# A change to a kernel

A Trainium2 kernel in raw Bass. Each change is traced through the code before it is run; then its result is given, and at the end why.

## The inputs

From the reference program:

~~~python
D_MODEL = 1024
BATCH = 1
SEQ = 256
DEPTH = 2
D_FF = 2816
NORM_EPS = 1e-6
LRU_WIDTH = 512
LRU_HEADS = 8
LRU_HEAD_DIM = LRU_WIDTH // LRU_HEADS
LRU_CONV_WIDTH = 4
LRU_C = 8.0
MLA_HEADS = 8
QK_NOPE_DIM = 64
QK_ROPE_DIM = 32
V_HEAD_DIM = 64
Q_LORA_RANK = 384
KV_LORA_RANK = 256
ROPE_THETA = 10000.0
Q_BLOCK = 128
CONV_CH = 512
CONV_WIDTH = 31
N_BRANCH = 3
IN_A = 2 * LRU_WIDTH
IN_B = Q_LORA_RANK + KV_LORA_RANK + QK_ROPE_DIM
IN_C = 2 * CONV_CH
IN_G = N_BRANCH * D_MODEL
D_IN = IN_A + IN_B + IN_C + IN_G
MAX_POS_OFFSET = 4096
HEAD_DIM = 64
FOX_HEADS = 4
NSA_HEADS = 8
NSA_KV_GROUPS = 2
DIL_HEADS = 4
MIX_WIDTH = (FOX_HEADS + NSA_HEADS + DIL_HEADS) * HEAD_DIM
DIL_PATTERNS = ((128, 1), (512, 4), (2048, 16))
ROPE_THETA_2 = 500000.0
ROPE_DIM = HEAD_DIM // 4
CMP_BLOCK = 32
CMP_STRIDE = 16
CMP_HIDDEN = 4 * HEAD_DIM
SEL_BLOCK = 64
SEL_TOPK = 16
NSA_WINDOW = 512
CONV_WIDTH_2 = 3
RMS_EPS = 1e-6
NEG_INF = -1e30
FORCE_SCORE = 1e9
N_IN = sum(IN_SPLITS)
def setup_inputs(seed=0):
    out = dict(first_inputs(seed))
    for name, value in second_inputs(seed + 1).items():
        if name != "x":
            out[name + "_2"] = value
    return out
def setup_inputs(seed=0):
    import zlib
    import numpy as np
    out = dict(_drawn_inputs(seed))
    spreads = {}
    factors = {'ffn1_norm': 3.328,
     'lru_b_gate': 32.303,
     'q_norm': 8.0,
     'kv_norm': 5.043,
     'conv_ln_g': 2.842,
     'ffn2_norm': 3.959,
     'b_nsa_gate_2': 8.0,
     'cmp_pos_k_2': 4.987,
     'conv_b_2': 4.937,
     'conv_ln_b': 5.925,
     'conv_b_out': 3.657}
    for name, (base, spread) in spreads.items():
        noise = np.random.default_rng([zlib.crc32(name.encode()), seed]).standard_normal(out[name].shape)
        drawn = base * np.exp(spread * noise) if base else spread * noise
        out[name] = __import__('jax').numpy.asarray(drawn.astype(out[name].dtype))
    for name, factor in factors.items():
        out[name] = (out[name] * factor).astype(out[name].dtype)
    return out
~~~

## The kernel

This version passes the check below. Parts that the changes do not touch are left out, as marked.

~~~python
import concourse.bass as bass
from concourse import mybir
from contextlib import ExitStack
import numpy as np
F32 = mybir.dt.float32
F32R = mybir.dt.float32r
I32 = mybir.dt.int32
ACT = mybir.ActivationFunctionType
ALU = mybir.AluOpType
AX = mybir.AxisListType
T = 256
P = 128
D = 1024
KT = D // P
# ... lines 15 to 33 left out
UNIT_ORDER1 = ([("pa", i) for i in range(4)]
# ... lines 35 to 37 left out
               + [("O", i) for i in range(5)])
UNIT_BLOCKS1 = dict(pa=16, pb=16, lr=8, pc=16, uq=12, uk=16, A=12, B=12, C=12, O=16)
MIX1_UNITS = [8 if u in (("O", 3), ("O", 4)) else UNIT_BLOCKS1[u[0]] for u in UNIT_ORDER1]
UNITS1 = FFN_UNITS + MIX1_UNITS + FFN_UNITS
PARTED1 = [dict(lr=0, uq=0, uk=0, A=8, B=8, C=8).get(u[0], n) for u, n in zip(UNIT_ORDER1, MIX1_UNITS)]
# ... lines 43 to 60 left out
def first_steps():
# ... lines 62 to 66 left out
    for u in range(8):
        s.append(("A", u))
        if u and u % 2 == 0:
            s.append(("V", u // 2 - 1))
# ... lines 71 to 73 left out
    s.append(("V", 3))
# ... lines 75 to 85 left out
    return s + [("O", i) for i in range(5)]
# ... lines 87 to 91 left out
FREER = dict(pb="a", pc="v", pa="a", stat_lat="a", uq="v", uk="a", uv="a", lr="a", li="a", S="v", T="a", V="a",
             A="v", C="a", B="v", O="v", stat_mu="v", stat_ln="a", stat="a", up="v", down="v") | {("pa", 0): "v", ("pa", 1): "v"}
FIXED_BANK = dict(stat_lat=7, stat_mu=7, stat_ln=7, stat=7, T=6, V=7)
class Groups:
    def __init__(self, steps, freer=FREER, fixed=FIXED_BANK):
        self.mark, self.bank, self.freer = {}, {}, {}
        marks = 0
# ... lines 99 to 105 stand in the diff
                self.mark[g] = marks
                continue
            if kind.startswith("up"):
# ... lines 109 to 114 left out
            elif kind == "cmp":
# ... lines 116 to 126 left out
            self.before[g] = last.get(bank)
            if who is None:
                continue
# ... lines 130 to 132 left out
        self.marks, self.last = marks, last
class Signal:
    def __init__(self, sem, per, ahead=0):
        self.sem, self.per, self.ahead = sem, per, ahead
    def __call__(self, layer, n):
        return self.sem, layer * self.per + (self.ahead * self.per + n)
def layer_steps1():
    ffn = lambda w: [(f"up{w}", j) for j in range(FT)] + [(f"down{w}", t) for t in range(KT)]
    return [("stat", 0)] + ffn(0) + [("stat", 1)] + STEPS1 + [("stat", 2)] + ffn(1)
def used_marks1(mark):
    out = [mark["up0", j] for j in range(FT)]
    out += [mark["down0", t] - 1 + half for t in range(KT) for half in range(2)]
    last = {("lr", 0): ("li", 1), ("uq", 0): ("uq", 1), ("uq", 2): ("uq", 3), ("uk", 0): ("uv", 1)}
    out += [mark[last.get(u, u)] for u in UNIT_ORDER1]
# ... lines 147 to 150 left out
FOX_HEADS, NSA_HEADS, DIL_HEADS, HD = 4, 8, 4, 64
GROUPS = 2
ATTN_SCALE = HD ** -0.5
CMP_BLOCK, CMP_STRIDE = 32, 16
N_CMP = (T - CMP_BLOCK) // CMP_STRIDE + 1
SLOT = 16
# ... lines 157 to 160 left out
KC, VC, NQ, KS, KW, FQ, FK, DQ, DK, FGATE = 0, 1, 2, 6, 7, 8, 10, 12, 14, 16
F_TILES = [(2 * i, 2 * i + 1) for i in range(8)] + [(16,)]
ROTATED = {0: (KC,), 1: (2, 3), 2: (4, 5), 3: (KS, KW), 6: (12, 13), 7: (14, 15)}
PAIRS2 = [(kind, i) for i in range(4) for kind in ("sel", "win")] + [("fox", 0), ("fox", 1), ("dil", 0), ("dil", 1)]
NPAIR = len(PAIRS2)
NSA_LAST = 8
LAST_OF_TILE = {m for m in range(NSA_LAST) if m % 2} | set(range(NSA_LAST, NPAIR))
O2_TILE = dict(fox=0, sel=2, win=2, dil=6)
# ... lines 169 to 186 stand in the diff
    s = MIX2_FIRST + [("SS", 0)]
    for m in range(NPAIR + 1):
# ... lines 189 to 196 stand in the diff
    s = list(MIX2_FIRST)
# ... lines 198 to 233 stand in the diff
UNIT_BLOCKS2 = dict(f=16, va=16, vb=4 * VB_COLS // P, ca=16, cmp=16, O=16)
UNITS2 = [8 if u == ("f", 8) else UNIT_BLOCKS2[u[0]] for u in UNIT_ORDER2] + FFN_UNITS
FFN2_AT = len(UNIT_ORDER2)
UNIT_OF2 = {u: n for n, u in enumerate(UNIT_ORDER2)}
def layer_steps2():
    return (STEPS2[:2] + [("stat", 0)] + STEPS2[2:] + [("stat", 1)] + [("up0", j) for j in range(2)] + [("stat", 2)] + [("up0", j) for j in range(2, FT)]
            + [("down0", t) for t in range(KT)] + [("stat", 3)])
def used_marks2(mark):
    both = {("va", 0): ("va", 1), ("vb", 0): ("vb", 1)}
    out = [mark[both.get(u, u)] for u in UNIT_ORDER2]
# ... lines 244 to 247 left out
CONST2, NCONST2 = columns([("perm", P), ("dil", 384), ("pick", FOX_HEADS * P), ("cmp_bias", 2 * SLOT), ("cmp_keep", 2 * SLOT),
# ... lines 249 to 254 left out
def build(nc, io):
    with ExitStack() as ctx:
# ... lines 257 to 320 left out
        with ExitStack() as phase:
# ... lines 322 to 326 left out
            h1 = sbuf("h1", [P, 4, 2 * SLOT], F32, phase)
            h_rep = sbuf("h_rep", [P, 2, 4, 2 * SLOT], F32, phase)
            k_cmp = sbuf("k_cmp", [P, 2 * SLOT], F32, phase)
# ... lines 330 to 332 left out
            p_cmp = sbuf("p_cmp", [P, 2 * NSA_HEADS, SLOT], F32, phase)
# ... lines 334 to 339 left out
        with ExitStack() as phase:
            feat = sbuf("feat", [P, 17, T], F32, phase)
            sbuf("offset_win", [P, 32], F32, phase)
            win = sbuf("win", [P, WIN], F32, phase)
# ... lines 344 to 349 left out
        banks = [ctx.enter_context(nc.psum_tensor(f"bank{b}", [P, 512], F32)) for b in range(4)]
        scores2 = ctx.enter_context(nc.psum_tensor("scores2", [P, 2, 512], F32))
        banks += [scores2[:, e] for e in range(2)]
        banks += [ctx.enter_context(nc.psum_tensor(f"bank{b}", [P, 512], F32)) for b in (6, 7)]
# ... lines 354 to 363 left out
        class Work:
# ... lines 365 to 380 left out
            def wait_banks_free(self, pe, layer, groups, taken=()):
                latest = {}
                for group in taken:
                    who, n = self.g.freer[group]
                    latest[who] = max(latest.get(who, n), n)
                for group in groups:
# ... lines 387 to 389 left out
                    latest[who] = max(latest.get(who, -10 ** 9), n - (self.freed[who].per if wrapped else 0))
# ... lines 391 to 455 left out
        work2 = Work("2", layer_steps2(), FREER2, FIXED_BANK2)
# ... lines 457 to 465 left out
        rotated = signal("rotated", 6)
        win_cleared = signal("win_cleared", 1)
        win_copied = signal("win_copied", 1)
# ... lines 469 to 481 left out
        max2_ready = signal("max2_ready", NPAIR)
        exp2_ready = signal("exp2_ready", NPAIR)
        sums2_ready = signal("sums2_ready", NPAIR)
        probs2_ready = signal("probs2_ready", 2 * NPAIR)
# ... lines 486 to 507 left out
        def load_unit(sp, s, src, more=0):
# ... lines 509 to 511 left out
            sp.dma_start(raw[:, s % RAW_SLOTS, 0:n], src).then_inc(stream.raw_full[s % RAW_SLOTS].sem, 16)
        def split_hi(act, s, more=0, half=0):
# ... lines 514 to 519 left out
            if parted:
                last = act.activation(w_hi[:, s % SPLIT_SLOTS, 0:parted], raw[:, s % RAW_SLOTS, 0:parted], ACT.Copy)
            if parted < n:
                count = (n - parted) // P
                cut = LAT_BLOCKS if unit_kind(s) == ("uq", 2) else count
                last = act.activation(whole_part(s, 0, cut), raw[:, s % RAW_SLOTS, parted:parted + cut * P], ACT.Copy)
                if cut < count:
                    last = act.activation(whole_part(s, cut, count - cut), raw[:, s % RAW_SLOTS, parted + cut * P:n], ACT.Copy)
            last.then_inc(stream.hi_ready.sem, 1)
        def split_hi_part(act, s, half):
# ... lines 530 to 534 left out
            act.activation(w_hi[:, s % SPLIT_SLOTS, at], raw[:, s % RAW_SLOTS, at],
                           ACT.Copy).then_inc(stream.hi_ready.sem if half else half_hi_ready.sem, 1)
# ... lines 537 to 570 left out
        def first_products(pe, nm, work, l, m, groups, stat, alone=0):
# ... lines 572 to 582 left out
            stat()
            for n, (out, s, half) in enumerate(outs):
# ... lines 585 to 592 left out
        def by_tiles(pe, work, l, groups, tile_ready, tile_used=None, stat_after=None, stat=None, alone=0):
            outs = [(work.out(g)[:, half * T:half * T + T], s, half) for g, s in groups for half in range(2)]
            order = [(k, outs[2 * n:2 * n + 2]) for n in range(2) for k in range(alone)] + [(k, outs) for k in range(alone, KT)]
            for k, some in order:
# ... lines 597 to 609 left out
                if k == stat_after and some[-1] == outs[-1]:
                    stat()
# ... lines 612 to 619 left out
        def norm_pe(pe, work, nm, l, n, tokens=False):
            pe.wait_ge(*nm.sq_summed(l, KT * n + KT))
            pe.wait_ge(*work.bank_free(l, ("stat", n)))
            bank = work.out(("stat", n))
# ... lines 624 to 632 left out
        def square_sums_pe(pe, work, nm, l, n, tiles):
            if tiles[0] == 0:
                pe.wait_ge(*work.bank_free(l, ("stat", n)))
            for t in tiles:
                pe.wait_ge(*nm.sq_ready(l, KT * n + t + 1))
                last = pe.matmul(work.out(("stat", n))[:, 0:T], ones, sq[:, t % 2], start=t == 0, stop=t == KT - 1)
                last.then_inc(nm.sq_summed.sem, 1)
        def norm_act_root(act, work, nm, l, n, into, width=T, loaded=False):
            if not loaded:
                act.preload_act_table_set(LOG_EXP)
            act.wait_ge(*work.done(l, ("stat", n)))
            act.activation(into[:, 0:width], work.out(("stat", n))[:, 0:width], ACT.Ln, scale=1.0 / D, bias=eps_col)
            act.drain().then_inc(work.freed_sem(("stat", n)), 1)
# ... lines 646 to 672 left out
        def square(act, nm, l, k, src, parity):
            act.wait_ge(*nm.sq_summed(l, k - 2))
            act.activation(sq[:, parity], src, ACT.Square).then_inc(nm.sq_ready.sem, 1)
# ... lines 676 to 766 left out
        def ffn_act(act, l, w, at, then, split):
            up, down, work = f"up{w}", f"down{w}", work1
            def gated(j, more, parity, split_next):
# ... lines 770 to 773 left out
                act.activation(hid_hi[:, more + j], hid[:, parity], ACT.Copy).then_inc(hid_hi_ready.sem, 1)
# ... lines 775 to 855 left out
        def load_loop(sp, src, at, count, skip=0):
# ... lines 857 to 917 left out
        def mixer1_pe(pe, l):
# ... lines 919 to 924 left out
            for kind, i in STEPS1[3:]:
# ... lines 926 to 945 left out
                if kind == "S":
# ... lines 947 to 951 left out
                    continue
                if kind == "T":
                    transpose_pe(pe, work, l, g, probs_ready(l, i + 1), probs1, i % 2)
                    continue
                if kind == "V":
# ... lines 957 to 965 left out
                    continue
                if kind == "Cg":
# ... lines 968 to 971 left out
                    continue
# ... lines 973 to 997 left out
                elif kind in ("A", "C", "B"):
                    for k in range(KT if kind != "C" else 0):
                        product(pe, out[:, 0:T], s, k, h_hi[:, k], h_lo[:, k], k == 0, k == KT - 1)
                    if i == 0:
                        pe.wait_ge(*(ya_made(l, 1) if kind == "A" else cv_made(l, 1) if kind == "C" else work.taken(l, ("V", 3))))
                    for k in range(4):
                        y = dict(A=xa, B=o1, C=conv)[kind][:, k]
                        last = whole_product(pe, out[:, T:2 * T], s, k, y, k == 0, k == 3)
                elif kind == "O":
# ... lines 1007 to 1017 left out
        def mixer1_act(act, l, split):
            work, at1 = work1, LAYER1_AT[l] + MIX1_AT
            for kind, i in EVAC1:
# ... lines 1021 to 1027 left out
                if kind == "pb":
                    act.wait_ge(*work.done(l, g))
                    for half in range(2):
                        t, src = 2 * i + half, out[:, half * T:half * T + T]
                        if t < 5:
                            act.activation(scr[:, t], src, ACT.Square, bias=col("b_pb", t))
                            last = act.activation(lat[:, t], src, ACT.Identity, bias=col("b_pb", t))
                        else:
                            last = act.activation(key_pe[64:P], src[64:P], ACT.Identity, bias=col("b_pb", 5, rows=slice(64, P)))
# ... lines 1037 to 1065 left out
                elif kind == "uq":
                    if i == 0:
                        act.wait_ge(*key_turned(l, 1))
                        act.activation(k1[64:P], key_pe[64:P].unsqueeze(1).to_broadcast([64, QKV_HEADS, T]),
                                       ACT.Copy).then_inc(key_rope_ready.sem, 1)
                    act.wait_ge(*work.done(l, g))
                    act.activation(q1[0:64, 2 * i:2 * i + 2], out[0:64, :].rearrange("p (h t) -> p h t", h=2),
                                   ACT.Copy).then_inc(q_nope_ready.sem, 1)
                elif kind == "uk":
                    act.wait_ge(*work.done(l, g))
                    for e in range(2):
                        last = act.activation(k1[0:64, 4 * i + e:4 * i + 4:2],
                                              out[64 * e:64 * e + 64, :].rearrange("p (h t) -> p h t", h=2), ACT.Copy)
                    last.then_inc(work.freed_sem(g), 1)
                elif kind == "uv":
                    act.wait_ge(*work.done(l, g))
                    act.activation(v1[:, i], out[:, :], ACT.Copy).then_inc(work.freed_sem(g), 1)
# ... lines 1083 to 1109 left out
                elif kind == "T":
                    act.wait_ge(*work.done(l, g))
                    if i >= 2:
                        act.wait_ge(*work.done(l, ("V", i // 2 - 1)))
                    act.activation(probs_t1[:, i % 2, :], out[:, 0:384], ACT.Copy).then_inc(work.freed_sem(g), 1)
                    if i + 2 >= QKV_HEADS:
                        split.until(at1 + UNIT_OF["A", i] + AHEAD)
                elif kind == "V":
                    act.wait_ge(*work.done(l, g))
                    act.activation(o1[:, i], out[:, 0:T], ACT.Copy).then_inc(work.freed_sem(g), 1)
                elif kind in ("A", "B", "C"):
# ... lines 1121 to 1126 left out
                    if kind == "C":
                        act.activation(y_b[:, i % 2], out[:, T:2 * T], ACT.Identity,
                                       bias=col("b_pw", i)).then_inc(work.freed_sem(g), 1)
                        if i == KT - 3:
                            split.until(at1 + UNIT_OF["O", 1])
                        for j in due(i, KT):
                            act.wait_ge(*merge_step(l, 2 * KT + j + 1))
                            act.activation(m_hi[:, j], merged[:, j], ACT.Copy).then_inc(m_hi_ready.sem, 1)
                        if i == KT - 1:
                            split.until(at1 + UNIT_OF["O", 2])
# ... lines 1137 to 1154 left out
                elif kind == "O":
# ... lines 1156 to 1191 left out
        def mixer1_dve(dve, l, split):
# ... lines 1193 to 1214 left out
            for kind, i in EVAC1:
# ... lines 1216 to 1314 left out
                elif kind in ("A", "B", "C"):
                    if kind == "A":
# ... lines 1317 to 1323 left out
                        continue
# ... lines 1325 to 1336 left out
                    if kind == "C":
                        for j in due(i, KT):
                            low_merged(j)
                        if i == KT - 1:
                            split.until(at1 + UNIT_OF["O", 2])
# ... lines 1342 to 1351 left out
                elif kind == "O":
                    dve.wait_ge(*work.done(l, g))
                    for half, t in enumerate(O_TILES[i]):
# ... lines 1355 to 1361 left out
        def c2(name, n=0, rows=slice(0, P), width=1):
# ... lines 1363 to 1365 left out
        def pair2(m):
            kind, i = PAIRS2[m]
            if kind in ("sel", "win"):
                k, at = (KS, 0) if kind == "sel" else (KW, GROUPS * HD)
# ... lines 1370 to 1372 left out
            q, k, at = (FQ, FK, 0) if kind == "fox" else (DQ, DK, 256)
            bias = fox_bias[:, 2 * i:2 * i + 2] if kind == "fox" else c2("dil", width=384).unsqueeze(1).to_broadcast([P, 2, 384])
# ... lines 1375 to 1378 left out
        def mixer2_pe(pe, l):
# ... lines 1380 to 1382 left out
            first_products(pe, n2, work, l, 0, [(("f", i + 1), at2 + i) for i in range(2)], lambda: None)
            norm_pe(pe, work, n2, l, 0, tokens=True)
            pe.wait_ge(consts2_in.sem, 16)
# ... lines 1386 to 1394 stand in the diff
                if g == ("K", 0):
                    weights_ready(pe, at2 + UNIT_OF2["O", 3])
                if g in UNIT_OF2 and kind != "O":
# ... lines 1398 to 1404 stand in the diff
                elif kind == "R":
                    for half, t in enumerate(ROTATED[i]):
                        last = pe.matmul(out[:, half * T:half * T + T], c2("perm", width=P), feat[:, t], start=True, stop=True)
                elif kind in ("va", "vb"):
# ... lines 1409 to 1415 stand in the diff
                    pe.wait_ge(*win_split(l, 1))
                    for j in range(8):
                        at = 512 * i + 32 * (j + 8 * (kind == "cmp"))
                        last = tokens_product(pe, out[:, 0:2 * P], s, 2 * P * j, 2 * P, win_hi[:, at:at + P], win_lo[:, at:at + P],
                                              kind == "ca" and j == 0, kind == "cmp" and j == 7)
                elif kind == "ct":
                    for t in range(4):
                        last = pe.transpose(out[:, P * t:P * t + P], h1_rows[:, t // 2, P * (t % 2):P * (t % 2) + P], ident)
                elif kind == "c2":
                    pe.wait_ge(*rep_ready(l, 1))
                    for e in range(GROUPS):
                        rows = slice(64 * e, 64 * e + 64)
                        for t in range(2):
                            pe.matmul(out[rows, 0:SLOT], v2("w2k", HD * t, width=HD), h1[:, t, SLOT * e:SLOT * e + SLOT],
# ... lines 1430 to 1433 left out
                elif kind == "SC":
                    pe.wait_ge(*rotated(l, 3))
                    for q in range(2):
                        for tile in range(4):
                            at = 2 * SLOT * (4 * q + tile)
                            last = pe.matmul(out[:, at:at + 2 * SLOT], feat[:, NQ + tile, q * P:(q + 1) * P], k_cmp[:],
                                             start=True, stop=True)
                elif kind == "TC":
# ... lines 1442 to 1444 left out
                elif kind == "cum":
                    pe.wait_ge(*decay_summed(l, 1))
                    for half in range(2):
                        last = pe.matmul(out[:, half * T:half * T + T], c2("pick", P * (2 * i + half), slice(0, FOX_HEADS), P),
                                         decay[:, 3], start=True, stop=True)
                elif kind == "SS":
                    q, k = pair2(i)[:2]
                    need = {0: 3, 10: 6}.get(i)
                    if need:
                        pe.wait_ge(*rotated(l, need))
                    both = [slice(0, 64), slice(64, P)]
                    for e, rows in enumerate(both):
                        pe.matmul(scores2[:, e, 0:P], feat[rows, q, 0:P], feat[rows, k, 0:P], start=True, stop=True)
                    for e, rows in enumerate(both):
# ... lines 1459 to 1463 left out
                elif kind in ("V", "W"):
                    values = pair2(i)[2]
                    more = PAIRS2[i][0] == "win"
# ... lines 1467 to 1472 left out
                elif kind == "J":
# ... lines 1474 to 1476 left out
                elif kind in ("K", "O"):
                    if kind == "K" or i == 0:
                        pe.wait_ge(*o2_split(l, O_NEEDS[i if kind == "K" else KT - 1]))
                    for t in range(KT) if kind == "K" else O2_UNITS[i]:
                        for j in [i if kind == "K" else KT - 1]:
                            k, half, s = O_ORDER[j], t % 2, at2 + UNIT_OF2["O", t // 2]
                            at = slice((half * KT + k) * P, (half * KT + k + 1) * P)
                            into, hi, lo = banks[t // 2][:, half * T:half * T + T], w_hi[:, s % SPLIT_SLOTS, at], w_lo[:, s % SPLIT_SLOTS, at]
                            skip = half == 1
# ... lines 1486 to 1491 stand in the diff
        v_tile = lambda i: v_own[:, 2 * i:2 * i + 2].rearrange("p e d -> p (e d)")
        def tile_of(m):
            kind, i = PAIRS2[m]
            return O2_TILE[kind] + i
        SPLIT_AT = {("J", 0): 1, ("J", 1): 2, ("W", 8): 3, ("W", 9): 4, ("W", 10): 5, ("W", 11): 6}
# ... lines 1497 to 1502 stand in the diff
                g = (kind, i)
                out = work.out(g)
                if g in UNIT_OF2 and g in MIX2_FIRST and g != ("vb", 1):
# ... lines 1506 to 1525 stand in the diff
                    act.activation(v2a[:, i], out[:, :], ACT.Identity, scale=rinv[:, T + i:T + i + 1]).then_inc(work.freed_sem(g), 1)
                elif kind == "forget":
                    act.wait_ge(*forget_abs(l, 1))
                    act.activation(decay[:, 2], decay[:, 1], ACT.Exp, scale=-1.0).then_inc(forget_exp.sem, 1)
                elif kind == "high":
# ... lines 1531 to 1538 left out
                elif kind == "cmp":
                    act.activation(h1_rows[:, i], out[:, 0:2 * P], ACT.Gelu_apprx_tanh).then_inc(work.freed_sem(g), 1)
                elif kind == "ct":
                    act.activation(h1[:], out.rearrange("p (a c) -> p a c", a=4)[:, :, 0:2 * SLOT], ACT.Copy).then_inc(work.freed_sem(g), 1)
                elif kind == "c2":
                    act.activation(v_cmp[:], out[:, P:P + HD], ACT.Copy)
                    act.activation(k_cmp[0:64, 0:SLOT], out[0:64, 0:SLOT], ACT.Copy)
                    act.activation(k_cmp[64:P, SLOT:2 * SLOT], out[64:P, 0:SLOT], ACT.Copy).then_inc(work.freed_sem(g), 1)
                elif kind == "SC":
                    act.wait_ge(*cmp_shifted(l, 1))
                    act.activation(p_cmp[:], p_cmp[:], ACT.Exp).then_inc(cmp_exp.sem, 1)
                elif kind == "TC":
                    act.activation(p_cmp_t[:], out[:, 0:T], ACT.Copy).then_inc(work.freed_sem(g), 1)
                elif kind == "exp":
                    act.wait_ge(*max2_ready(l, i + 1))
                    for e in range(2):
                        for q, at in enumerate((slice(0, P), slice(P, 384))):
# ... lines 1556 to 1559 left out
                elif kind == "norm":
                    act.wait_ge(*sums2_ready(l, i + 1))
                    for e in range(2):
                        for q, at in enumerate((slice(0, P), slice(P, 384))):
# ... lines 1564 to 1566 left out
                elif kind == "T":
                    if i >= 2:
                        act.wait_ge(*work.done(l, values2(i // 2 - 1)[0]))
                    act.activation(probs_t2[:, i % 2, :], out[:, 0:384], ACT.Copy).then_inc(work.freed_sem(g), 1)
                elif kind == "W" and i < NSA_LAST:
# ... lines 1572 to 1578 stand in the diff
                    for half, t in enumerate(O2_UNITS[i]):
                        square(act, n2, l, KT + t + 1, out[:, half * T:half * T + T], t % 2)
                    if i < 2:
# ... lines 1582 to 1586 left out
        def mixer2_dve(dve, l, split):
# ... lines 1588 to 1598 left out
            mask = lambda name, q: c2(name, SLOT * q, width=SLOT).unsqueeze(1).to_broadcast([P, NSA_HEADS, SLOT])
            spread = lambda r: row_cmp[:, r].unsqueeze(2).to_broadcast([P, 2 * NSA_HEADS, SLOT])
            dve.memset(k_cmp[:], 0.0)
# ... lines 1602 to 1607 stand in the diff
                    split.until(at2 + UNIT_OF2[g] + AHEAD)
                if kind == "low":
                    split.until(at2 + UNIT_OF2[i])
                if kind == "win_low":
                    dve.wait_ge(*win_hi_ready(l, 1))
                    dve.tensor_tensor(win_lo[:], win[:], win_hi[:].bitcast(F32), ALU.subtract).then_inc(win_split.sem, 1)
# ... lines 1614 to 1616 left out
                if kind == "R":
                    tiles = ROTATED[i]
                    n, width = len(tiles), len(tiles) * T
                    part = feat[:, tiles[0]:tiles[0] + n]
# ... lines 1621 to 1625 left out
                    dve.tensor_tensor(part, part, wide(cos2), ALU.mult)
                    dve.drain()
                    dve.tensor_tensor(part, part, rot, ALU.add).then_inc(rotated.sem, 1)
                    if i == 3:
                        split.until(at2 + UNIT_OF2["vb", 1] + AHEAD)
                elif g == ("f", 8):
# ... lines 1632 to 1634 left out
                    dve.drain()
                    dve.tensor_scalar(decay[:, 0], decay[:, 0], v2("b_forget", rows=slice(0, FOX_HEADS)), None, ALU.add)
                    dve.drain()
# ... lines 1638 to 1644 stand in the diff
                        last = dve.tensor_tensor(w, w, v2(name, width=16).unsqueeze(2).to_broadcast([P, 16, 32]), ALU.add)
                    last.then_inc(win_made.sem, 1)
                elif g == ("vb", 1):
# ... lines 1648 to 1650 left out
                elif kind == "ct":
                    dve.wait_ge(*work.taken(l, g))
                    for t in range(2):
                        last = dve.tensor_copy(h_rep[:, t], h1[:, 2 + t].unsqueeze(1).to_broadcast([P, 4, 2 * SLOT]))
                    last.then_inc(rep_ready.sem, 1)
                elif kind == "c2":
                    dve.wait_ge(*work.taken(l, g))
                    dve.tensor_tensor(v_own[:], v_cmp[:].unsqueeze(1).to_broadcast([P, NSA_HEADS, HD]),
                                      c2("own", width=NSA_HEADS).unsqueeze(2).to_broadcast([P, NSA_HEADS, HD]),
                                      ALU.mult).then_inc(own_ready.sem, 1)
                elif kind == "SC":
                    dve.wait_ge(*work.done(l, g))
                    src = out[:, 0:2 * NSA_HEADS * SLOT].rearrange("p (h n) -> p h n", n=SLOT)
                    for q in range(2):
                        last = dve.scalar_tensor_tensor(per_q(p_cmp, q), per_q(src, q), ATTN_SCALE, mask("cmp_bias", q), ALU.mult, ALU.add)
# ... lines 1666 to 1670 left out
                elif kind == "SC_norm":
# ... lines 1672 to 1688 left out
                elif kind == "cum":
# ... lines 1690 to 1693 left out
                        dve.tensor_tensor(fox_bias[:, h, 0:P], causal[:, 0:P], c[:, 0:P], ALU.subtract)
                        last = dve.tensor_tensor(fox_bias[:, h, P:384], causal[:, P:384], c, ALU.subtract)
                    last.then_inc(work.freed_sem(g), 1)
# ... lines 1697 to 1702 stand in the diff
                    dve.scalar_tensor_tensor(probs2[:, i % 2], scores2[:, :, 0:384], ATTN_SCALE, bias, ALU.mult,
                                             ALU.add).then_inc(work.freed_sem(scores), 1)
                    dve.drain()
# ... lines 1706 to 1721 left out
                elif kind == "W" and i >= NSA_LAST:
# ... lines 1723 to 1726 left out
                elif kind == "O" and i < 3:
# ... lines 1728 to 1734 left out
                elif kind == "J":
                    pair = scr[:, 2 * i:2 * i + 2]
                    dve.wait_ge(*work.taken(l, ("W", 4 * i + 3)))
# ... lines 1738 to 1740 left out
                elif kind == "J_low":
                    pair = scr[:, 2 * i:2 * i + 2]
                    dve.wait_ge(*o2_hi_ready(l, SPLIT_AT["J", i]))
                    dve.tensor_tensor(o2_lo[:, 2 + 2 * i:4 + 2 * i], pair, o2_hi[:, 2 + 2 * i:4 + 2 * i].bitcast(F32),
                                      ALU.subtract).then_inc(o2_split.sem, 1)
        def scaled_output(dve, l, i):
            out = work2.out(("O", i))
            dve.wait_ge(*n2.sq_ready(l, KT + O2_UNITS[i][1] + 1))
            for half, t in enumerate(O2_UNITS[i]):
                dve.tensor_scalar(scr[:, t], out[:, half * T:half * T + T], v2("norm1", t), None, ALU.mult)
            dve.drain().then_inc(work2.freed_sem(("O", i)), 1)
        def post_norm_dve(dve, l, n, low, after_first=None):
# ... lines 1753 to 1763 left out
            if low is not None:
                dve.drain()
                for t in range(KT):
                    low(t)
# ... lines 1768 to 1774 left out
        def ffn2_act(act, l, split):
# ... lines 1776 to 1778 left out
            def high_part(j, more):
                act.wait_ge(*hid2_made(l, more + (j + 1)))
                act.activation(hid_hi[:, more + j], hid[:, j % 2], ACT.Copy).then_inc(hid2_hi_ready.sem, 1)
            def gated(j, more, split_next):
                parity, raw_ = j % 2, j < RAW_UNITS2
                src = scaled[:, parity] if raw_ else banks[j % 4]
# ... lines 1785 to 1788 left out
                act.activation(silu, src[:, 0:T], ACT.Identity, scale=wcol(more + j, 0, 2), bias=bcol(more + j, 0))
                act.activation(conv2[:, parity], src[:, T:2 * T], ACT.Identity, scale=wcol(more + j, 1, 2),
# ... lines 1791 to 1823 left out
        def ffn2_dve(dve, l, split):
# ... lines 1825 to 1830 left out
            def gated(j, more, split_next):
# ... lines 1832 to 1837 left out
                for back in (1, 2):
                    for half, into in enumerate((silu, conv2[:, parity])):
                        part = into[:, back:T]
                        last = dve.scalar_tensor_tensor(part, out[:, half * T:half * T + T - back],
                                                        wcol(more + j, half, 2 - back), part, ALU.mult, ALU.add)
# ... lines 1843 to 1866 left out
        def rotary(e, table, pos, whole, part, freq, phase, done):
# ... lines 1868 to 1874 left out
            for less in (6.28125, 0.0019350051879882812, 3.019915981956753e-07):
                e.drain()
                e.tensor_scalar(part, whole, -less, None, ALU.mult)
                e.drain()
                e.tensor_tensor(table, table, part, ALU.add)
# ... lines 1880 to 2032 left out
        def _(pool):
# ... lines 2034 to 2047 left out
                scale_x(pool, n1, l, 2)
                sum_squares(pool, n1, l, 2 * KT + 1)
                sum_squares(pool, n1, l, 3 * KT + 1)
# ... lines 2051 to 2056 stand in the diff
    k, c = w.shape
    return w.reshape(k // P, P, c).transpose(1, 0, 2).reshape(P, -1)
def unit(*parts):
# ... lines 2060 to 2065 left out
        for half in range(2):
# ... lines 2067 to 2072 left out
def mixer1_units(i, l):
# ... lines 2074 to 2083 left out
    for part in range(2):
        for t in range(4):
            b = np.zeros((P, P), w.dtype)
            for e in range(2):
                b[64 * e:64 * e + 64, 64 * e:64 * e + 64] = i["lru_w_gate"][l, 2 * t + e, :, 64 * part:64 * part + 64]
            gates.append(b)
    branches = dict(A=(0, "lru_w_out"), B=(1, "mla_w_o"), C=(2, "conv_w_out"))
    out = []
    for kind, n in UNIT_ORDER1:
# ... lines 2093 to 2104 left out
        elif kind in branches:
# ... lines 2106 to 2116 left out
def vec1_of(i, l):
# ... lines 2118 to 2120 left out
    by = dict(b_pb=cols(np.concatenate([b[1024:1664], kpe])), b_pc=cols(b[1696:2720]), b_pa=cols(b[0:1024]),
# ... lines 2122 to 2135 left out
def const_of(i):
# ... lines 2137 to 2143 left out
    parts = dict(ones=np.ones((P, P)), ident=np.eye(P), causal=causal_bias(), freq1=freq, phase1=phase,
# ... lines 2145 to 2153 left out
def mixer2_units(i, l):
    names = ("fq", "fk", "fv", "ff", "nq", "kc", "vc", "ks", "vs", "kw", "vw", "ng", "dq", "dk", "dv")
    widths = (256, 256, 256, 4, 512, 128, 128, 128, 128, 128, 128, 24, 256, 256, 256)
    w = dict(zip(names, np.split(i["w_in_2"][l], np.cumsum(widths)[:-1], axis=1)))
# ... lines 2158 to 2160 left out
    va = np.concatenate([w["fv"], w["dv"]], axis=1)
# ... lines 2162 to 2166 left out
    for kind, n in UNIT_ORDER2:
        if kind == "f":
            out.append(tiles_of(tiles, F_TILES[n]))
        elif kind in ("va", "vb"):
            out.append(unit(tile_blocks((va if kind == "va" else vb)[512 * n:512 * n + 512])))
        elif kind in ("ca", "cmp"):
            half = D * (kind == "cmp")
# ... lines 2174 to 2178 left out
def vec2_of(i, l):
    pos = lambda a: a.reshape(16, 2 * HD).T
    by = dict(norm1=cols(i["attn_post_norm_2"][l]),
# ... lines 2182 to 2189 left out
def const2_of():
# ... lines 2191 to 2203 left out
    n = np.arange(SLOT)
    keep = np.stack([(n[None] < N_CMP) & (n[None] * CMP_STRIDE + CMP_BLOCK - 1 <= (p + P * half)[:, None]) for half in range(2)], axis=1)
    own = np.zeros((P, NSA_HEADS))
    for head in range(NSA_HEADS):
        own[SLOT * head:SLOT * head + SLOT, head] = 1
    parts = dict(perm=perm, dil=dil, pick=pick.reshape(P, -1), cmp_bias=np.where(keep, 0.0, MASKED).reshape(P, -1),
# ... lines 2210 to 2234 left out
~~~

## The check

Each version is built for the chip and then run in the instruction-level simulator with its race detector on. The run must end, and the outputs must be finite and agree with the reference within bounds. A version can fail by a data race, a semaphore race, a deadlock, NaN or inf, wrong values, a read of memory that it has not written, or a refusal by the build. The simulator fills memory that was never written with NaN and refuses most reads of bytes that still belong to an earlier tile.

## Change 1, to the kernel above

~~~diff
--- before.py
+++ after.py
@@ -99,7 +99,7 @@
         self.freed_until, main, last, self.before = {"a": 0, "v": 0}, 0, {}, {}
         for kind, i in steps:
             g = (kind, i)
-            if kind in NOT_ON_PE:
+            if kind in NO_GROUP:
                 continue
             if kind == "K":
                 marks += 1
@@ -169,18 +169,17 @@
 O_ORDER = [2, 3, 4, 5, 0, 1, 6, 7]
 O_NEEDS = [1, 1, 2, 2, 3, 4, 5, 6]
 MIX2_FIRST = [("f", 1), ("f", 2), ("f", 3), ("vb", 0), ("R", 1), ("vb", 1), ("R", 2), ("R", 3), ("f", 0)]
-BETWEEN = {0: [("R", 0), ("f", 8)], 1: [("win", 1), ("win", 2), ("f", 5)], 2: [("win", 4), ("va", 0)], 3: [("va", 1)],
-           4: [("ca", 0), ("cmp", 0), ("ca", 1), ("cmp", 1)], 5: [("f", 6)], 6: [("c2", 0), ("cum", 0)], 7: [("f", 7)], 8: [("R", 7)],
-           9: [("J", 0), ("J", 1)], 10: [("K", 1), ("K", 2)], 11: [("K", 4)], 12: [("K", 6)]}
-BEHIND = {0: [("win", 0), ("f", 4)], 1: [("win", 3)], 5: [("ct", 0)], 6: [("cum", 1), ("R", 6)], 7: [("SC", 0)], 8: [("TC", 0)],
-          9: [("K", 0)], 10: [("K", 3)], 11: [("K", 5)]}
-HIGH_EARLY = {0: ("va", 0), 1: ("ca", 0), 5: ("O", 0), 6: ("O", 2), 8: ("O", 3)}
-HIGH_MID = {4: ("f", 7), 5: ("O", 1)}
-HIGH_LATE = {0: ("va", 1), 1: ("cmp", 0), 3: ("cmp", 1)}
-LOW_EARLY = {0: ("f", 5), 1: ("va", 1), 2: ("cmp", 0), 4: ("ca", 1), 5: ("f", 7), 6: ("O", 1)}
-LOW_MID = {1: ("ca", 0), 4: ("cmp", 1), 6: ("O", 2), 8: ("O", 3)}
-LOW_LATE = {0: ("va", 0), 4: ("f", 6), 5: ("O", 0)}
+HALVED = (("f", 5), ("f", 6), ("f", 7), ("va", 0), ("va", 1))
+BETWEEN = {0: [("R", 0), ("f", 8)], 1: [("open", ("f", 5))], 2: [("open", ("f", 6))], 3: [("ca", 0)], 4: [("ca", 1)],
+           5: [("open", ("va", 0))], 6: [("c2", 0), ("open", ("va", 1))], 7: [("cum", 0), ("open", ("f", 7))],
+           8: [("R", 7), ("J", 0), ("cum", 1)], 9: [("J", 1), ("K", 0)], 10: [("K", 2)], 11: [("K", 4)]}
+BEHIND = {0: [("f", 4)], 1: [("f", 5)], 2: [("f", 6)], 3: [("cmp", 0), ("R", 6)], 4: [("cmp", 1)], 5: [("ct", 0), ("va", 0)],
+          6: [("SC", 0), ("va", 1)], 7: [("f", 7), ("TC", 0)], 9: [("K", 1)], 10: [("K", 3)], 11: [("K", 5)], 12: [("K", 6)]}
+HIGH = {0: ("ca", 0), 1: ("cmp", 0), 2: ("ca", 1), 3: ("va", 0), 4: ("va", 1), 5: ("O", 0), 7: ("O", 2), 8: ("O", 3)}
+LOW_FIRST = {1: ("ca", 0), 3: ("cmp", 1), 4: ("va", 0), 5: ("f", 7), 8: ("O", 2)}
+LOW_LATER = {0: ("f", 6), 1: ("cmp", 0), 2: ("ca", 1), 4: ("va", 1), 5: ("O", 0), 7: ("O", 1), 8: ("O", 3)}
 NOT_ON_PE = ("win", "Cg")
+NO_GROUP = NOT_ON_PE + ("open",)
 def values2(m):
     return [(("W" if m in LAST_OF_TILE else "V"), m)] if 0 <= m < NPAIR else []
 def second_steps():
@@ -189,8 +188,8 @@
         s += [("T", 2 * m - 2)] if m else []
         s += BETWEEN.get(m, [])
         s += [("T", 2 * m - 1)] if m else []
+        s += [("SS", m + 1)] if m + 1 < NPAIR else []
         s += BEHIND.get(m, [])
-        s += [("SS", m + 1)] if m + 1 < NPAIR else []
         s += values2(m - 1)
     return s + [("O", i) for i in range(4)]
 def act_steps2():
@@ -198,36 +197,35 @@
     for m in range(NPAIR + 1):
         s += [("T", 2 * m - 2)] if m else []
         s += [("exp", m)] if m < NPAIR else []
-        s += [("high", HIGH_EARLY[m])] if m in HIGH_EARLY else []
-        s += [("norm", m)] if m < NPAIR else []
-        s += [("high", HIGH_MID[m])] if m in HIGH_MID else []
         s += BETWEEN.get(m, [])
         s += [("T", 2 * m - 1)] if m else []
-        s += [("high", HIGH_LATE[m])] if m in HIGH_LATE else []
         s += [("forget", 0)] if m == 0 else []
+        s += [("norm", m)] if m < NPAIR else []
+        s += [("win", 0)] if m == 2 else []
+        s += [("high", HIGH[m])] if m in HIGH else []
         s += BEHIND.get(m, [])
+        s += [("J_high", m - 8)] if m in (8, 9) else []
         s += [g for g in values2(m - 1) if g[0] == "W"]
     return s + [("O", i) for i in range(4)]
 def dve_steps2():
-    s = list(MIX2_FIRST)
-    for m in range(NPAIR + 2):
-        s += [("max", m)] if m < NPAIR else []
-        s += [g for g in values2(m - 2) if g[0] == "W"]
-        s += [("low", LOW_EARLY[m])] if m in LOW_EARLY else []
-        s += [("win_low", 0)] if m == 3 else []
+    s = MIX2_FIRST + [("max", 0), ("low", ("f", 5))]
+    for m in range(NPAIR + 1):
         s += [("sums", m)] if m < NPAIR else []
-        s += [("low", LOW_MID[m])] if m in LOW_MID else []
+        s += [("SC_norm", 0)] if m == 7 else []
+        s += [("low", LOW_FIRST[m])] if m in LOW_FIRST else []
+        s += BETWEEN.get(m, [])
+        s += [("max", m + 1)] if m + 1 < NPAIR else []
+        s += [("win", 0)] if m == 1 else [("win_low", 0)] if m == 2 else []
+        s += [("low", LOW_LATER[m])] if m in LOW_LATER else []
+        s += BEHIND.get(m, [])
         s += [("forget", m)] if 1 <= m <= 5 else []
-        s += [("SC_norm", 0)] if m == 8 else []
-        s += BETWEEN.get(m, [])
-        s += [("J_low", 0), ("J_low", 1)] if m == 9 else []
-        s += [("low", LOW_LATE[m])] if m in LOW_LATE else []
-        s += BEHIND.get(m, [])
+        s += [("J_low", m - 8)] if m in (8, 9) else []
+        s += [g for g in values2(m - 1) if g[0] == "W"]
     return s + [("O", i) for i in range(4)]
 STEPS2, ACT2, DVE2 = second_steps(), act_steps2(), dve_steps2()
 FREER2 = dict(f="v", R="v", va="a", vb="a", ca=None, cmp="a", ct="a", c2="a", SC="v", TC="a", cum="v", SS="v", T="a", V=None, W="v",
               J="v", O="v", stat="a", up="v", down="a") | {("W", m): "a" for m in range(NSA_LAST)}
-FIXED_BANK2 = dict(stat=7, SS=4, T=6, V=7, W=7) | {("O", i): i for i in range(4)}
+FIXED_BANK2 = dict(stat=7, SS=4, T=6, V=7, W=7) | {("J", 1): 7} | {("O", i): i for i in range(4)}
 WIN = 2 * 512 + 96
 O2_UNITS = [(0, 1), (2, 3), (4, 5), (6, 7)]
 UNIT_ORDER2 = [g for g in STEPS2 if g[0] in ("f", "va", "vb", "ca", "cmp", "O")]
@@ -1386,9 +1384,12 @@
             for kind, i in STEPS2[2:]:
                 if kind in NOT_ON_PE:
                     continue
+                opening = kind == "open"
+                kind, i = i if opening else (kind, i)
                 g = (kind, i)
+                part = (0, 1) if g not in HALVED else (0,) if opening else (1,)
                 out = work.out(g)
-                opens = kind not in ("V", "W", "cmp", "K", "O") or (kind in ("V", "W") and PAIRS2[i][0] != "win")
+                opens = part != (1,) and kind not in ("V", "W", "cmp", "K", "O") or (kind in ("V", "W") and PAIRS2[i][0] != "win")
                 from_psum = {"R": [("f", i)], "SC": [("c2", 0)], "ct": [("cmp", 1)], "SS": [("f", 5)] if i == NSA_LAST else [],
                              "V": [("T", 2 * i + 1)], "W": [("T", 2 * i + 1)], "J": [("TC", 0)]}.get(kind, [])
                 work.wait_banks_free(pe, l, [("O", n) for n in range(4)] if g == ("K", 0) else [g] if opens else [], from_psum)
@@ -1398,7 +1399,7 @@
                     s = at2 + UNIT_OF2[g]
                     weights_ready(pe, s)
                 if kind == "f":
-                    for half, t in enumerate(F_TILES[i]):
+                    for half in part if i < 8 else (0,):
                         for k in range(KT):
                             last = product(pe, out[:, half * T:half * T + T], s, half * KT + k, h_hi[:, k], h_lo[:, k],
                                            k == 0, k == KT - 1)
@@ -1409,7 +1410,7 @@
                     s = at2 + UNIT_OF2[kind, 0]
                     weights_ready(pe, s + 1)
                     width = 512 if kind == "va" else VB_COLS
-                    for k in range(KT):
+                    for k in range(KT // 2 * part[0], KT // 2 * (part[-1] + 1)):
                         last = tokens_product(pe, out[:, 0:width], s + k // 4, (k % 4) * width, width,
                                               h_hi[:, k, i * P:(i + 1) * P], h_lo[:, k, i * P:(i + 1) * P], k == 0, k == KT - 1)
                 elif kind in ("ca", "cmp"):
@@ -1486,6 +1487,8 @@
                             pe.matmul(into, hi, o2_hi[:, k], start=j == 0 and half == 0, stop=False, skip_group_check=skip)
                             pe.matmul(into, hi, o2_lo[:, k], start=False, stop=False, skip_group_check=skip)
                             last = pe.matmul(into, lo, o2_hi[:, k], start=False, stop=j == KT - 1, skip_group_check=skip)
+                if opening:
+                    continue
                 last.then_inc(work.done_sem.sem, 1)
                 if kind == "O" and i:
                     square_sums_pe(pe, work, n2, l, 1, {1: (0, 1), 2: (2, 3), 3: (4, 5, 6)}[i])
@@ -1497,6 +1500,16 @@
         def win_views(tile, par, e):
             v = feat[64 * e:64 * e + 64, tile].rearrange("p (n j a) -> p a j n", j=8, a=2)
             return v[:, par, :, 0:N_CMP], v[:, par, :, 1:N_CMP + 1]
+        def mixer2_pool(pool, l):
+            pool.wait_ge(*win_cleared(l, 1))
+            pool.wait_ge(*rotated(l, 4))
+            for which, tile in enumerate((KC, VC)):
+                for par in range(2):
+                    dst = win[64 * par:64 * par + 64, 512 * which:512 * which + 512].rearrange("p (j c) -> p j c", c=32)
+                    for e in range(GROUPS):
+                        for upper, src in enumerate(win_views(tile, par, e)):
+                            last = pool.tensor_copy(dst[:, 8 * upper:8 * upper + 8, SLOT * e:SLOT * e + N_CMP], src)
+            last.then_inc(win_copied.sem, 1)
         def mixer2_act(act, l, split):
             work, at2 = work2, LAYER2_AT[l]
             for kind, i in ACT2:
@@ -1506,20 +1519,11 @@
                     split.until(at2 + UNIT_OF2[g] + AHEAD)
                 if g == ("O", 0):
                     act.preload_act_table_set(LOG_EXP)
+                if kind == "open":
+                    continue
                 if kind in ("va", "vb", "cmp", "ct", "c2", "TC", "T", "W", "O"):
                     act.wait_ge(*work.done(l, g))
-                if kind == "win" and i < 4:
-                    which, par = i // 2, i % 2
-                    if i == 0:
-                        act.wait_ge(*win_cleared(l, 1))
-                        act.wait_ge(*rotated(l, 4))
-                    for e in range(GROUPS):
-                        for upper, src in enumerate(win_views((KC, VC)[which], par, e)):
-                            dst = win[64 * par:64 * par + 64, 512 * which:512 * which + 512].rearrange("p (j c) -> p j c", c=32)
-                            last = act.activation(dst[:, 8 * upper:8 * upper + 8, SLOT * e:SLOT * e + N_CMP], src, ACT.Copy)
-                    if i == 3:
-                        last.then_inc(win_copied.sem, 1)
-                elif g == ("win", 4):
+                if kind == "win":
                     act.wait_ge(*win_made(l, 1))
                     act.activation(win_hi[:], win[:], ACT.Copy).then_inc(win_hi_ready.sem, 1)
                 elif kind == "va":
@@ -1572,7 +1576,7 @@
                     act.activation(scr[:, PAIRS2[i][1]], out[:, 0:T], ACT.Copy).then_inc(work.freed_sem(g), 1)
                 elif kind == "W":
                     act.activation(o2_hi[:, tile_of(i)], out[:, 0:T], ACT.Copy).then_inc(o2_hi_ready.sem, 1)
-                elif kind == "J":
+                elif kind == "J_high":
                     act.wait_ge(*joined(l, i + 1))
                     act.activation(o2_hi[:, 2 + 2 * i:4 + 2 * i], scr[:, 2 * i:2 * i + 2], ACT.Copy).then_inc(o2_hi_ready.sem, 1)
                 elif kind == "O":
@@ -1602,6 +1606,8 @@
             dve.memset(win[:], 0.0).then_inc(win_cleared.sem, 1)
             dve.wait_ge(*n2.std_ready(l, 1))
             for kind, i in DVE2:
+                if kind == "open":
+                    continue
                 g = (kind, i)
                 out = work.out(g)
                 if g in UNIT_OF2 and g in MIX2_FIRST and g not in (("vb", 1), ("f", 0)):
@@ -1638,7 +1644,7 @@
                     dve.tensor_scalar(decay[:, 1], decay[:, 0], -1.0, None, ALU.mult)
                     dve.drain()
                     dve.tensor_tensor(decay[:, 1], decay[:, 1], decay[:, 0], ALU.max).then_inc(forget_abs.sem, 1)
-                elif g == ("win", 4):
+                elif kind == "win":
                     dve.wait_ge(*win_copied(l, 1))
                     for which, name in enumerate(("pos_k", "pos_v")):
                         w = win[:, 512 * which:512 * which + 512].rearrange("p (j c) -> p j c", c=32)
@@ -1697,6 +1703,8 @@
                 elif kind == "max":
                     bias = pair2(i)[3]
                     scores = ("SS", i)
+                    if PAIRS2[i][0] == "fox":
+                        dve.drain()
                     dve.wait_ge(*work.done(l, scores))
                     if i >= 2:
                         dve.wait_ge(*work.done(l, ("T", 2 * i - 3)))
@@ -2051,6 +2059,8 @@
             for l in range(DEPTH):
                 for n in (0, 2, 3):
                     sum_squares(pool, n2, l, KT * n + 1)
+                    if n == 0:
+                        mixer2_pool(pool, l)
                     if n == 2:
                         scale_x(pool, n2, l, 3)
 def tile_blocks(w):
~~~

### Trace

1. Hunks in order.
   - `NO_GROUP` replaces `NOT_ON_PE` in `Groups`.
   - New `BETWEEN`, `BEHIND`, `HIGH`, `LOW_FIRST`, `LOW_LATER` and `HALVED` tables. PE now places `SS m+1` before `BEHIND`.
   - `act_steps2` and `dve_steps2` are reordered.
   - `("J", 1)` is fixed in bank 7.
   - PE runs the first half of a halved group at its `open` step, with no `done_sem` increment.
   - `mixer2_pool` copies `feat` tiles 0 and 1 into `win`.
   - ACT loses the window copies and gains `J_high`. DVE skips `open`, takes `win` by kind, and drains before fox `max`.
   - The Pool block calls `mixer2_pool` after `sum_squares` for n = 0.

2. Do the new names resolve? ACT computes `out = work.out(g)` before its `continue` for `open`. The passing ACT list already sends `("exp", 0)` and `("high", ("va", 0))` through that same line, and neither is a group, so the lookup tolerates such keys. PE unpacks `kind, i = i` first, so g is the real group. `UNIT_ORDER2` filters on `g[0]`, so `open` entries add no unit. `for half in part if i < 8 else (0,)` gives f 8 one tile.

3. Do freed counts keep their order on DVE? `freer[g]` carries a number, so DVE must free in PE order.
   - PE: f1 f2 f3 R1 R2 R3 f0 SS0; R0 f8 SS1 f4; SS2 f5; SS3 f6; SS4 R6; SS5; SS6; SS7 SC; cum0 SS8 f7; R7 J0 cum1 SS9; J1 SS10 W8; SS11 W9; W10; W11.
   - DVE: the first list, then max 0, then per m `BETWEEN`, max m+1, `BEHIND`, W m-1. At m = 0: R0 f8 max1 f4. At m = 7: cum0 max8 f7. At m = 9: J1 max10 W8.
   
   The lists are identical, which rules out a wait met by the wrong increment.

4. The same question for ACT. PE gives vb0 vb1; T0 T1; T2 T3 W1; T4 T5 cmp0; T6 T7 cmp1 W3; T8 T9 ct va0; T10 c2 T11 va1 W5; T12 T13 TC; T14 T15 W7. ACT at m = 6 runs T10, exp, c2, T11, norm, SC, va1, W5, and at m = 5 ct then va0. The orders match.

5. Can another group take an opened bank? The allocator lines are left out. The four O banks 0 to 3 suggest a rotation over four. Under it f5 is 0, f6 1, ca0/cmp0 2, R6 3, ca1/cmp1 0, ct 1, va0 2, c2 3, SC 0, va1 1, cum0 2, f7 3, TC 0, R7 1, J0 2, cum1 3. Between open va0 and va0 only ct runs (bank 1). Between open va1 and va1 only SC runs (bank 0). T, SS and V/W use 6, 4/5 and 7. No main group falls between ca i and cmp i. Each opening still waits, because `part != (1,)` holds for (0,).

6. Do the halves accumulate correctly? For f5, open writes columns 0:256 with k 0..7. The second part starts columns 256:512 with `k == 0`. The Trainium skill's PSUM page says `first_mm` clears bits over the bank, not data. The first half is already complete, so it stays intact. For va, `range(0, 4)` then `range(4, 8)` keeps start only at k = 0 and stop only at k = 7, with no other start in that bank. The done increment comes after the second part.

7. Does splitting deadlock? Units: f8 6, f4 7, f5 8, f6 9, ca0 10, cmp0 11, ca1 12, cmp1 13, va0 14, va1 15, f7 16, O0..O3 17..20. `SPLIT_SLOTS` is not printed; K reads four O units together, so four is the tightest value.
   - High at m = 0 reaches 10 and needs 6 used (f8, `BETWEEN` 0).
   - m = 1: 11 needs f4. m = 2: 12 needs f5. m = 3: 14 needs ca0, issued in `BETWEEN` 3 before T5.
   - m = 4: 15 needs cmp0. m = 5: 17 needs cmp1. m = 7: 18 and 19 need va1, done at m = 6. m = 8: 20 needs f7, done at m = 7.
   
   All of these are met from earlier PE work. Open va0 at m = 5 waits for `s + 1`, unit 15, whose low half is split by DVE at m = 4. Open f7 at m = 7 has its low half from m = 5. K0 at m = 9 has O3 from m = 8. The riskiest is DVE `LOW_FIRST[3]`, cmp1, before max 4: ACT's high at m = 3 needs norm 3 and T5, neither of which needs max 4. That breaks the suspected cycle.

8. Window path. DVE clears `win` and increments `win_cleared`; Pool waits for it and for `rotated(l, 4)`. The fourth rotation is R0 at m = 0, after R1, R2, R3. VC was written by f0 earlier on DVE, and R0 has `dve.drain()` before its final add, so both tiles have landed. Destinations are 64 x 8 x 15, the shapes ACT used, all SBUF float32 on Pool. Is the increment on the last copy enough? The GPSIMD page says an instruction completes when all eight cores are done and each core takes its share in turn, so earlier shares precede it. No copy reads another's output, so the page's cross-core stale-read warning does not apply.

9. Consumers: DVE `win` at m = 1 waits for `win_copied`, ACT `win` at m = 2 for `win_made`, DVE `win_low` at m = 2 for `win_hi_ready`, and ca0 at m = 3 for `win_split(l, 1)`. The next layer's memset follows all of these. Pool depends on nothing after R0, so no cycle forms.

10. Fox bias: cum0 is now immediately followed by max 8, and cum1 by max 9. Same-engine read after write is unsafe without a fence by the skill's VectorE page, which asks for a semaphore or an intervening op. The added `dve.drain()` stands between them, as in the kernel's other DVE chains. Forget steps 1..5 all precede cum0 at m = 7.

11. The joins. J1 in bank 7 opens after W7 is freed by ACT, and W8 opens after J1 is freed by DVE. No main group follows K0, so banks 0 to 3 stay with the O sums. o2_hi order is J_high 0 (m = 8), J_high 1 (m = 9), W8, matching `SPLIT_AT` 1, 2, 3. K0 needs split 1 (J_low 0, m = 8), K2 at m = 10 needs 2 (m = 9), K4 at m = 11 needs 3 (W8, m = 9), K5 needs 4 (W9, m = 10), and K6 at m = 12 needs 5 (W10, m = 11). None needs later PE work.

12. Other reads. SS8 at m = 7 waits for f5 freed; SS10 at m = 9 waits for rotated 6, with R7 at m = 8. Fox W8 reads `v2a`: its wait for T17 on ACT's counter lies beyond va1. SC_norm at m = 7 follows ACT's SC at m = 6. Overlays between the two `phase` stacks and the forget code are left out and stay unjudged.

13. Weighing: no fault appears on the printed lines. Residual risk lies in hidden buffer overlays with va moved later, in the slot counts, and in the Pool copies. The riskiest new access is Pool's write of `win`, closed by `dve.wait_ge(*win_copied(l, 1))` with Pool's own two waits. The forecast is a pass.

Verdict before the run: it passes the check (chance of passing: 79 in 100).

### Result

The version passed the check.

## Why change 1 passed

A near version failed with a data race:

~~~text
RaceCondition: Single-core race (core 0)
READ(fox_bias) without proper synchronization with prior op WRITE(fox_bias) which is DVE instruction #1303, but this READ is only synchronized with DVE instructions through #1301.
Prior Instruction I-16231 : DVE TensorTensor wait:S[group_done_2]>=185 out=[dt.float32@fox_bias_set:[[1536, 128], [1, 128]]] in=[dt.float32@const_set+256:[[736, 128], [1, 128]], dt.float32@bank3_set:[[512, 128], [1, 128]]] op=AluOpType.subtract 
[cut]
~~~

From that version to this one:

~~~diff
--- before.py
+++ after.py
@@ -1704,4 +1704,6 @@
                     bias = pair2(i)[3]
                     scores = ("SS", i)
+                    if PAIRS2[i][0] == "fox":
+                        dve.drain()
                     dve.wait_ge(*work.done(l, scores))
                     if i >= 2:
~~~

The new step tables put `("cum", 0)` directly before max 8 on DVE, because `open` is skipped, and `("cum", 1)` directly before max 9. Max of a fox pair reads `fox_bias[:, 2 * i:2 * i + 2]`, which `cum` has just written. The PE wait on `("SS", i)` does not cover those DVE writes.

In the earlier tables both `cum` steps stood at m = 6. Max 7, with its own `dve.drain()`, ran before max 8, so a drain already stood between the bias writes and their reader.

The near version has the new order without `if PAIRS2[i][0] == "fox":` and its `dve.drain()`. Its message reports the write as DVE `#1303` and the read synchronized only through `#1301`. The write has no printed offset in `fox_bias` and waits for `group_done_2>=185`. One layer counts 132 marks and `("cum", 0)` is the 53rd, so this is `("cum", 0)`, of layer 1 if that signal's `ahead` is 0, which is not printed. The reader is likely max 8, since the message is cut.

The deciding rule is in the message and on the VectorE page: program order alone does not make a same-engine read after write safe. That the drain satisfies the checker is shown by the two runs. Its effect on a chip is not run.

The trace in hindsight. The forecast was right, and step 10 decided it: it found max 8 directly behind `cum` 0 and max 9 behind `cum` 1, and closed both with the added drain.

Step 5 is false at "cum0 2". The message prints `bank3_set` as the input of the write at mark 185 = 132 + 53, which is `("cum", 0)`. The step's rotation was a guess, since the allocator lines are left out.

Step 7 assumed four split slots. Step 12 left the overlays unjudged.

The pass settles, for the simulator only, that the opened banks, the split order, the Pool window copies and those overlays hold.

To carry over. When a reordering of per-engine step lists brings a DVE reader directly behind the DVE writer of its operand, check that a drain or a semaphore wait still stands between them. Other DVE ops in between did not satisfy the checker: the reported write is the first of the `fox_bias` writes in `("cum", 0)`, and more DVE writes follow it before max 8. A wait on a different engine's group need not cover that write.
